# Deeper prefetch of the QKV weight chunks: a fourth buffer for the first two groups, placed in the still-unused third-group part of the q/k region

A Trainium2 kernel in raw Bass, reviewed for correctness before it was run.

## The reference

~~~python
import math
import jax, jax.numpy as jnp
from jax import lax
import numpy as np
D_MODEL = 1024
BATCH = 1
SEQ = 256
DEPTH = 2
DEC_BATCH = 8
DEC_SEQ = 1
PAST_LEN = 2048
PAGE_SIZE = 128
N_HEADS = 16
HEAD_DIM = 64
WINDOWS = (128, 512, 2048)
DILATIONS = (1, 4, 16)
N_DGROUPS = 3
BAND = 128
N_BUCKETS = 32
MAX_DISTANCE = 2048
POOL_WINDOWS = (2, 4, 8, 16)
POOL_CH = D_MODEL // 4
POOL_STATE = max(POOL_WINDOWS) - 1
N_EGROUPS = 4
EXPERTS_PER_GROUP = 4
N_EXPERTS = N_EGROUPS * EXPERTS_PER_GROUP
TOP_K = 2
D_EXPERT = D_MODEL // 2
MOE_BLOCK = 1024
N_ATT = (DEPTH + 1) // 2
N_POOL = DEPTH // 2
RMS_EPS = 1e-6
NEG = -1e30
kernel_name = 'hybrid_dilated_pool_hmoe_step'
def rms_norm(x, g):
    xf = x.astype(jnp.float32)
    y = xf * lax.rsqrt(jnp.mean(xf * xf, axis=-1, keepdims=True) + RMS_EPS) * g.astype(jnp.float32)
    return y.astype(x.dtype)
def t5_bucket(dist):
    max_exact = N_BUCKETS // 2
    df = jnp.maximum(dist, max_exact).astype(jnp.float32)
    large = max_exact + (jnp.log(df / max_exact) / math.log(MAX_DISTANCE / max_exact)
                         * (N_BUCKETS - max_exact)).astype(jnp.int32)
    large = jnp.minimum(large, N_BUCKETS - 1)
    return jnp.where(dist < max_exact, dist, large)
def project_qkv(u, w_qkv, q_gain, k_gain):
    b, t, _ = u.shape
    z = jnp.einsum('btd,df->btf', u, w_qkv).reshape(b, t, N_DGROUPS, 3, N_HEADS, HEAD_DIM)
    q = rms_norm(z[:, :, :, 0], q_gain[:, None, :])
    k = rms_norm(z[:, :, :, 1], k_gain[:, None, :])
    return q, k, z[:, :, :, 2]
def softmax_parts(s, valid):
    s = jnp.where(valid, s, NEG)
    m = jnp.max(s, axis=-1, keepdims=True)
    p = jnp.exp(s - m)
    den = jnp.sum(p, axis=-1)
    return p, den, m[..., 0] + jnp.log(den)
def dilated_band(q, k, v, window, dilation, bias_tab):
    b, s_len, h, e = q.shape
    n_step = window // dilation
    n_sub = -(-s_len // dilation)
    nb = -(-n_sub // BAND)
    lp = nb * BAND
    pad = lp * dilation - s_len
    def to_sub(t):
        t = jnp.pad(t, ((0, 0), (0, pad), (0, 0), (0, 0)))
        return t.reshape(b, lp, dilation, h, e).transpose(0, 2, 1, 3, 4).reshape(b, dilation, nb, BAND, h, e)
    def with_prev(t):
        prev = jnp.pad(t[:, :, :-1], ((0, 0), (0, 0), (1, 0), (0, 0), (0, 0), (0, 0)))
        return jnp.concatenate([prev, t], axis=3)
    def from_sub(t):
        t = t.reshape((b, dilation, lp) + t.shape[4:])
        t = jnp.swapaxes(t, 1, 2)
        return t.reshape((b, lp * dilation) + t.shape[3:])[:, :s_len]
    qs = to_sub(q)
    ks = with_prev(to_sub(k))
    vs = with_prev(to_sub(v))
    qi = jnp.arange(BAND)[:, None]
    kj = jnp.arange(2 * BAND)[None, :]
    step = BAND + qi - kj
    blk = jnp.arange(nb)[:, None, None]
    valid = (step >= 0) & (step <= n_step) & ((blk > 0) | (kj >= BAND))
    bias = bias_tab.astype(jnp.float32)[t5_bucket(jnp.maximum(step, 0) * dilation)]
    sc = jnp.einsum('brnqhe,brnkhe->brnhqk', qs, ks, preferred_element_type=jnp.float32) * (HEAD_DIM ** -0.5)
    sc = sc + jnp.transpose(bias, (2, 0, 1))
    p, den, lse = softmax_parts(sc, valid[:, None])
    o = jnp.einsum('brnhqk,brnkhe->brnqhe', p, vs.astype(jnp.float32)) / jnp.moveaxis(den, 3, 4)[..., None]
    return from_sub(o), from_sub(jnp.moveaxis(lse, 3, 4))
def dilated_gather(q, k_ext, v_ext, buf_len, window, dilation, bias_tab):
    t_new = q.shape[1]
    n_step = window // dilation
    steps = jnp.arange(n_step + 1)
    idx = buf_len + jnp.arange(t_new)[:, None] - steps[None, :] * dilation
    valid = idx >= 0
    idx = jnp.maximum(idx, 0)
    kg = k_ext[:, idx]
    vg = v_ext[:, idx]
    bias = bias_tab.astype(jnp.float32)[t5_bucket(steps * dilation)].T
    sc = jnp.einsum('bthe,btmhe->bhtm', q, kg, preferred_element_type=jnp.float32) * (HEAD_DIM ** -0.5)
    sc = sc + bias[:, None, :]
    p, den, lse = softmax_parts(sc, valid)
    o = jnp.einsum('bhtm,btmhe->bthe', p, vg.astype(jnp.float32)) / jnp.swapaxes(den, 1, 2)[..., None]
    return o, jnp.swapaxes(lse, 1, 2)
def merge_groups(outs, lses):
    w = jax.nn.softmax(jnp.stack(lses), axis=0)
    return jnp.sum(w[..., None] * jnp.stack(outs), axis=0)
def attn_prompt(u, w_qkv, q_gain, k_gain, w_o, rel_bias):
    b, t, _ = u.shape
    q, k, v = project_qkv(u, w_qkv, q_gain, k_gain)
    outs, lses, new_kv = [], [], []
    for g, (win, dil) in enumerate(zip(WINDOWS, DILATIONS)):
        tab = rel_bias[:, g * N_HEADS:(g + 1) * N_HEADS]
        o, l = dilated_band(q[:, :, g], k[:, :, g], v[:, :, g], win, dil, tab)
        outs.append(o)
        lses.append(l)
        keep = min(win, t)
        new_kv.append(jnp.stack([k[:, t - keep:, g], v[:, t - keep:, g]], axis=2))
    o = merge_groups(outs, lses).reshape(b, t, N_HEADS * HEAD_DIM).astype(u.dtype)
    return jnp.einsum('btf,fd->btd', o, w_o), new_kv
def attn_sample(u, bufs, w_qkv, q_gain, k_gain, w_o, rel_bias):
    b, t, _ = u.shape
    q, k, v = project_qkv(u, w_qkv, q_gain, k_gain)
    outs, lses, new_kv = [], [], []
    for g, (win, dil) in enumerate(zip(WINDOWS, DILATIONS)):
        buf = bufs[g]
        buf_len = buf.shape[1]
        k_ext = jnp.concatenate([buf[:, :, 0], k[:, :, g].astype(buf.dtype)], axis=1)
        v_ext = jnp.concatenate([buf[:, :, 1], v[:, :, g].astype(buf.dtype)], axis=1)
        tab = rel_bias[:, g * N_HEADS:(g + 1) * N_HEADS]
        o, l = dilated_gather(q[:, :, g], k_ext, v_ext, buf_len, win, dil, tab)
        outs.append(o)
        lses.append(l)
        new_kv.append(jnp.stack([k_ext[:, -buf_len:], v_ext[:, -buf_len:]], axis=2))
    o = merge_groups(outs, lses).reshape(b, t, N_HEADS * HEAD_DIM).astype(u.dtype)
    return jnp.einsum('btf,fd->btd', o, w_o), new_kv
def pool_mix(u_ext, n_out, w, bias, scale):
    bsz, length, _ = u_ext.shape
    uf = u_ext.astype(jnp.float32)
    cs = jnp.concatenate([jnp.zeros_like(uf[:, :1]), jnp.cumsum(uf, axis=1)], axis=1)
    e = jnp.arange(length - n_out, length)
    parts = []
    for gi, win in enumerate(POOL_WINDOWS):
        sl = slice(gi * POOL_CH, (gi + 1) * POOL_CH)
        cg = cs[:, :, sl]
        total = cg[:, e + 1] - cg[:, jnp.maximum(e + 1 - win, 0)]
        cnt = jnp.minimum(win, e + 1).astype(jnp.float32)
        parts.append(total / cnt[None, :, None] - uf[:, length - n_out:, sl])
    z = jnp.stack(parts, axis=2)
    y = jnp.einsum('bngc,gcf->bngf', z, w.astype(jnp.float32)).reshape(bsz, n_out, D_MODEL)
    y = (y + bias.astype(jnp.float32)) * scale.astype(jnp.float32)
    return y.astype(u_ext.dtype)
def route(u, wgr, bgr, wer, ber):
    uf = u.astype(jnp.float32)
    pg = jax.nn.softmax(uf @ wgr.astype(jnp.float32) + bgr.astype(jnp.float32), axis=-1)
    gi = jnp.argmax(pg, axis=-1)
    gw = jnp.max(pg, axis=-1)
    le = (uf @ wer.astype(jnp.float32) + ber.astype(jnp.float32)).reshape(-1, N_EGROUPS, EXPERTS_PER_GROUP)
    le_sel = jnp.take_along_axis(le, gi[:, None, None], axis=1)[:, 0]
    tv, ti = lax.top_k(le_sel, TOP_K)
    pw = jax.nn.softmax(tv, axis=-1) * gw[:, None]
    eid = gi[:, None] * EXPERTS_PER_GROUP + ti
    return jnp.sum(jax.nn.one_hot(eid, N_EXPERTS, dtype=jnp.float32) * pw[..., None], axis=1)
def moe_ffn(h, g_norm, wgr, bgr, wer, ber, wg, wu, wd):
    b, t, d = h.shape
    n = b * t
    u = rms_norm(h, g_norm).reshape(n, d)
    gates = route(u, wgr, bgr, wer, ber).astype(u.dtype)
    def experts(args):
        ub, gb = args
        a = jnp.einsum('td,edf->tef', ub, wg)
        c = jnp.einsum('td,edf->tef', ub, wu)
        hh = jax.nn.silu(a) * c * gb[:, :, None]
        return jnp.einsum('tef,efd->td', hh, wd)
    if n > MOE_BLOCK and n % MOE_BLOCK == 0:
        out = lax.map(experts, (u.reshape(-1, MOE_BLOCK, d), gates.reshape(-1, MOE_BLOCK, N_EXPERTS))).reshape(n, d)
    else:
        out = experts((u, gates))
    return h + out.reshape(b, t, d).astype(h.dtype)
def setup_inputs(seed: int = 0) -> dict:
    key = jax.random.key(seed)
    ks = jax.random.split(key, 24)
    def nrm(k, shape, s=1.0):
        return s * jax.random.normal(k, shape, jnp.float32)
    def gain(k, shape):
        return 1.0 + 0.02 * jax.random.normal(k, shape, jnp.float32)
    qkv_cols = N_DGROUPS * 3 * N_HEADS * HEAD_DIM
    hd = N_HEADS * HEAD_DIM
    return {
        'x_prompt': nrm(ks[0], (BATCH, SEQ, D_MODEL)),
        'x_sample': nrm(ks[1], (DEC_BATCH, DEC_SEQ, D_MODEL)),
        'cache_kv_w128': nrm(ks[2], (N_ATT, DEC_BATCH, min(WINDOWS[0], PAST_LEN), 2, N_HEADS, HEAD_DIM)),
        'cache_kv_w512': nrm(ks[3], (N_ATT, DEC_BATCH, min(WINDOWS[1], PAST_LEN), 2, N_HEADS, HEAD_DIM)),
        'cache_kv_w2048': nrm(ks[4], (N_ATT, DEC_BATCH, min(WINDOWS[2], PAST_LEN), 2, N_HEADS, HEAD_DIM)),
        'state_pool': nrm(ks[5], (N_POOL, DEC_BATCH, POOL_STATE, D_MODEL)),
        'w_qkv': nrm(ks[6], (N_ATT, D_MODEL, qkv_cols), D_MODEL ** -0.5),
        'q_norm': gain(ks[7], (N_ATT, N_DGROUPS, HEAD_DIM)),
        'k_norm': gain(ks[8], (N_ATT, N_DGROUPS, HEAD_DIM)),
        'w_o': nrm(ks[9], (N_ATT, hd, D_MODEL), hd ** -0.5),
        'rel_bias': nrm(ks[10], (N_BUCKETS, N_DGROUPS * N_HEADS), 0.1),
        'attn_norm': gain(ks[11], (N_ATT, D_MODEL)),
        'pool_norm': gain(ks[12], (N_POOL, D_MODEL)),
        'pool_w': nrm(ks[13], (N_POOL, len(POOL_WINDOWS), POOL_CH, POOL_CH), POOL_CH ** -0.5),
        'pool_b': nrm(ks[14], (N_POOL, D_MODEL), 0.01),
        'pool_scale': gain(ks[15], (N_POOL, D_MODEL)),
        'ffn_norm': gain(ks[16], (DEPTH, D_MODEL)),
        'router_group_w': nrm(ks[17], (DEPTH, D_MODEL, N_EGROUPS), D_MODEL ** -0.5),
        'router_group_b': nrm(ks[18], (DEPTH, N_EGROUPS), 0.01),
        'router_expert_w': nrm(ks[19], (DEPTH, D_MODEL, N_EXPERTS), D_MODEL ** -0.5),
        'router_expert_b': nrm(ks[20], (DEPTH, N_EXPERTS), 0.01),
        'w_gate': nrm(ks[21], (DEPTH, N_EXPERTS, D_MODEL, D_EXPERT), D_MODEL ** -0.5),
        'w_up': nrm(ks[22], (DEPTH, N_EXPERTS, D_MODEL, D_EXPERT), D_MODEL ** -0.5),
        'w_down': nrm(ks[23], (DEPTH, N_EXPERTS, D_EXPERT, D_MODEL), D_EXPERT ** -0.5),
    }
def reference(x_prompt, x_sample, cache_kv_w128, cache_kv_w512, cache_kv_w2048, state_pool,
              w_qkv, q_norm, k_norm, w_o, rel_bias, attn_norm, pool_norm, pool_w, pool_b,
              pool_scale, ffn_norm, router_group_w, router_group_b, router_expert_w,
              router_expert_b, w_gate, w_up, w_down):
    hp, hs = x_prompt, x_sample
    kv_p = [[], [], []]
    kv_s = [[], [], []]
    pool_p, pool_s = [], []
    for i in range(DEPTH):
        if i % 2 == 0:
            a = i // 2
            up = rms_norm(hp, attn_norm[a])
            us = rms_norm(hs, attn_norm[a])
            yp, newp = attn_prompt(up, w_qkv[a], q_norm[a], k_norm[a], w_o[a], rel_bias)
            ys, news = attn_sample(us, (cache_kv_w128[a], cache_kv_w512[a], cache_kv_w2048[a]),
                                   w_qkv[a], q_norm[a], k_norm[a], w_o[a], rel_bias)
            for g in range(N_DGROUPS):
                kv_p[g].append(newp[g])
                kv_s[g].append(news[g])
        else:
            p = i // 2
            up = rms_norm(hp, pool_norm[p])
            us = rms_norm(hs, pool_norm[p])
            yp = pool_mix(up, up.shape[1], pool_w[p], pool_b[p], pool_scale[p])
            pool_p.append(up[:, -POOL_STATE:])
            u_ext = jnp.concatenate([state_pool[p].astype(us.dtype), us], axis=1)
            ys = pool_mix(u_ext, us.shape[1], pool_w[p], pool_b[p], pool_scale[p])
            pool_s.append(u_ext[:, -POOL_STATE:])
        hp = hp + yp
        hs = hs + ys
        hp = moe_ffn(hp, ffn_norm[i], router_group_w[i], router_group_b[i], router_expert_w[i],
                     router_expert_b[i], w_gate[i], w_up[i], w_down[i])
        hs = moe_ffn(hs, ffn_norm[i], router_group_w[i], router_group_b[i], router_expert_w[i],
                     router_expert_b[i], w_gate[i], w_up[i], w_down[i])
    new_kv_w128_prompt = jnp.stack(kv_p[0])
    new_kv_w512_prompt = jnp.stack(kv_p[1])
    new_kv_w2048_prompt = jnp.stack(kv_p[2])
    new_pool_prompt = jnp.stack(pool_p)
    new_kv_w128_sample = jnp.stack(kv_s[0])
    new_kv_w512_sample = jnp.stack(kv_s[1])
    new_kv_w2048_sample = jnp.stack(kv_s[2])
    new_pool_sample = jnp.stack(pool_s)
    return (hp, hs, new_kv_w128_prompt, new_kv_w512_prompt, new_kv_w2048_prompt, new_pool_prompt,
            new_kv_w128_sample, new_kv_w512_sample, new_kv_w2048_sample, new_pool_sample)
_drawn_inputs = setup_inputs
def setup_inputs(seed=0):
    import zlib
    import numpy as np
    out = dict(_drawn_inputs(seed))
    spreads = {}
    factors = {'q_norm': 3.537,
     'k_norm': 3.595,
     'attn_norm': 2.818,
     'pool_b': 4.857,
     'pool_scale': 11.793,
     'router_expert_b': 19.989,
     'pool_norm': 2.909,
     'ffn_norm': 5.045,
     'router_group_b': 8.0}
    for name, (base, spread) in spreads.items():
        noise = np.random.default_rng([zlib.crc32(name.encode()), seed]).standard_normal(out[name].shape)
        drawn = base * np.exp(spread * noise) if base else spread * noise
        out[name] = __import__('jax').numpy.asarray(drawn.astype(out[name].dtype))
    for name, factor in factors.items():
        out[name] = (out[name] * factor).astype(out[name].dtype)
    return out
~~~

## The kernel before

This version passed the check below.

Parts that the change does not touch are left out, as marked.

~~~python
from contextlib import ExitStack
import concourse.bass as bass
from concourse import mybir
ALU = mybir.AluOpType
ACT = mybir.ActivationFunctionType
F32 = mybir.dt.float32
I32 = mybir.dt.int32
AX_X = mybir.AxisListType.X
ds = bass.ds
P = 128
DILATIONS = (1, 4, 16)
WINDOWS = (128, 512, 2048)
POOL_WINDOWS = (2, 4, 8, 16)
NEG = -1e30
RMS_EPS = 1e-6
class Chain:
    def __init__(self, eng, sem):
        self.eng, self.sem, self.base, self.k, self.i, self.per = eng, sem, 0, 0, 0, 0
    def __call__(self, instruction):
        instruction.then_inc(self.sem, 1)
        self.k += 1
        self.eng.wait_ge(self.sem, self.i * self.per + (self.base + self.k))
# ... lines 23 to 29 left out
def build(nc, x_prompt, x_sample, cache_w128, cache_w512, cache_w2048, state_pool, w_qkv, q_norm,
# ... lines 31 to 34 left out
    _, SEQ, D = x_prompt.shape
    NS = x_sample.shape[0]
    T = SEQ + NS
    KT = D // P
    G = len(WINDOWS)
    NB, GH = rel_bias.shape
    H = GH // G
    HD = D // H
    PAIRS = H // 2
    BH = NS * H
    NE = w_gate.shape[1]
    FT = w_gate.shape[3] // P
    NG = router_group_w.shape[2]
    EPG = NE // NG
    NR = NG + NE
    LAYERS = w_gate.shape[0]
    STATE = state_pool.shape[2]
    BV = 3 * P
    CW = 512
    SLOT = KT * CW
    TPC = CW // P
    NZ = 3 * KT
    NQK = 2 * KT
    CHUNKS = G * NZ // TPC
    caches = (cache_w128, cache_w512, cache_w2048)
    kv_p, kv_s = (kv128_p, kv512_p, kv2048_p), (kv128_s, kv512_s, kv2048_s)
    HALF = NS // 2
    CAP = 64
    NP = NE // 2
    MAX_ROUNDS = LAYERS * NP * -(-T // CAP)
    assert SEQ == 2 * P and BH == P and KT * P == D and LAYERS == 2 and NZ // TPC == 6
    v_dram = nc.dram_tensor("v_of_samples", [G, NS, D], F32, kind="Internal").ap()
    bias_dram = nc.dram_tensor("bias_by_distance", [PAIRS, G * BV * 2], F32, kind="Internal").ap()
    with ExitStack() as ctx:
        def sb(name, shape):
            return ctx.enter_context(nc.sbuf_tensor(name, shape, F32))
        def sem(name):
            return ctx.enter_context(nc.semaphore(name))
        ring_lo = sb("ring_lo", [P, 4 * SLOT])
        hT = sb("hT", [P, KT, T])
        uT = sb("uT", [P, KT, T])
        oT = uT
        region_a = sb("region_a", [P, G * 2 * KT * T + 2 * G * D])
        scratch = sb("scratch", [P, 10752])
        ident = sb("ident", [P, P])
        ones = sb("ones", [P, P])
        blockones = sb("blockones", [P, P])
        epsc = sb("epsc", [P, 1])
        NVEC = 6 * KT + 2 * G
        vec_rows = sb("vec_rows", [NVEC, P])
        vecs = sb("vecs", [P, NVEC])
        gains = sb("gains", [P, 2])
        bucket_s = sb("bucket_s", [NB, G, P + 1])
        tab = sb("tab", [NB + 1, GH])
        tabrep = sb("tabrep", [NB, G, NS, H])
        same_batch = sb("same_batch", [BH, NS])
        rank = sb("rank", [P, NE])
        wr = sb("wr", [P, LAYERS, KT, NR])
        brow = sb("brow", [NR, LAYERS])
        rstd = sb("rstd", [P, 2, T])
        small = sb("small", [P, 64])
        tri = sb("tri", [P, P])
        slot_no = sb("slot_no", [P, CAP])
        rounds_f = sb("rounds_f", [P, LAYERS, NP + 1])
        rounds_i = ctx.enter_context(nc.sbuf_tensor("rounds_i", [1, LAYERS * (NP + 1)], I32))
        same_head = sb("same_head", [BH, H])
        def slot(s):
            if s < 4:
                return ring_lo[:, s * SLOT:(s + 1) * SLOT]
            return region_a[:, (s - 4) * SLOT:(s - 3) * SLOT]
        qk = region_a[:, 0:G * 2 * KT * T].rearrange("p (g w k t) -> p g w k t", g=G, w=2, k=KT)
        v_tok = region_a[:, G * 2 * KT * T:].rearrange("p (b g c) -> p b g c", b=2, g=G)
        def cut(start, shape, region=scratch):
            n = 1
            for s in shape:
                n *= s
            assert start + n <= region.shape[1], (start, n)
            names = "abcd"[:len(shape)]
            v = region[:, start:start + n]
            if len(shape) > 1:
                v = v.rearrange(f"p ({' '.join(names)}) -> p {' '.join(names)}",
                                **{c: s for c, s in zip(names, shape)})
            return v
        x_tok = cut(0, (3, D))
        sq = cut(4352, (KT, T))
        bucket_p = cut(6528, (G, BV))
        bias_rows = cut(7680, (G, BV, 2))
        zn = cut(0, (4, T))
        zsq = cut(4 * T, (2, T))
        zr = cut(6 * T, (2, T))
        zri = cut(8 * T, (2, T))
        k_tok = cut(8192, (D,)), cut(3072, (D,))
        s_keys = cut(10240, (G, BH))
# ... lines 128 to 133 left out
        s_rows = rstd[:].rearrange("p a t -> p (a t)")[:, 0:G * (P + 1)].rearrange("p (g k) -> p g k", g=G)
        p_masked = cut(3 * SLOT + 3072, (2, G, BH), ring_lo)
        p_newm = cut(3 * SLOT + 3840, (G, NS), ring_lo)
        p_newT = cut(3 * SLOT + 3864, (BH,), ring_lo)
        q_st = cut(6400, (2, G, SEQ))
        k_st = cut(7936, (2, G, SEQ))
        v_st = cut(0, (2, 2, G * P))
        probs = cut(1536, (2, 9 * P))
        probsT = cut(3840, (2, 9 * P))
        bias_t = ring_lo[:, 3 * SLOT:3 * SLOT + 4 * G * SEQ].rearrange("p (n x t) -> p n x t", n=2, t=2)
        u_tok = cut(0, (3, D))
        u_slots = cut(3072, (KT, P))
# ... lines 146 to 164 left out
        PAD = POOL_WINDOWS[-1]
        A0 = 2 * SLOT
        pw = cut(A0, (KT, D // 4), region_a)
        inv_count = cut(A0 + 2048, (4, SEQ), region_a)
        state = cut(A0 + 3072, (D,), region_a)
        state_sum = cut(A0 + 4096, (4, NS), region_a)
        ext = cut(A0 + 4128, (2, 2, PAD + SEQ), region_a)
        pool_z = cut(A0 + 5216, (KT, T), region_a)
        pool_tok = cut(A0 + 7328, (D,), region_a)
        ybuf = cut(A0 + 8352, (2, T), region_a)
        zs_tmp = cut(A0 + 8880, (2, NS), region_a)
        wide_ext = cut(A0 + 8896, (2, 2, PAD + SEQ), region_a)
        bank = [ctx.enter_context(nc.psum_tensor(f"bank{n}", [P, 512], F32)) for n in range(8)]
        spread_bank = [bank[n] for n in (2, 3, 6, 7)]
        z_bank = [bank[n] for n in (0, 1, 6, 7)]
        pool_bank = [bank[n] for n in (1, 2, 5, 6)]
        x_landed, ident_landed, vecs_landed = sem("x_landed"), sem("ident_landed"), sem("vecs_landed")
        tri_landed = sem("tri_landed")
        bias_parts_landed, consts_landed = sem("bias_parts_landed"), sem("consts_landed")
        cache_copied = sem("cache_copied")
        ring_full = [sem(f"ring_full{n}") for n in range(6)]
        ring_half = [sem(f"ring_half{n}") for n in range(6)]
        dve_own, pool_own = sem("dve_own"), sem("pool_own")
        setup_done, vecs_turned, bias_made = sem("setup_done"), sem("vecs_turned"), sem("bias_made")
        bias_copied, bias_stored = sem("bias_copied"), sem("bias_stored")
        x_turned, h_filled = sem("x_turned"), sem("h_filled")
        squares_ready, sums_ready = sem("squares_ready"), sem("sums_ready")
        root_ready, u_ready = sem("root_ready"), sem("u_ready")
        z_ready, zsq_ready, zsum_ready = sem("z_ready"), sem("zsq_ready"), sem("zsum_ready")
        zroot_ready, zn_ready, zn_kept = sem("zroot_ready"), sem("zn_ready"), sem("zn_kept")
        z_turned, z_stored, tokens_sent = sem("z_turned"), sem("z_stored"), sem("tokens_sent")
        q_rows_landed, q_spread = sem("q_rows_landed"), sem("q_spread")
        k_landed = [sem(f"k_landed{n}") for n in range(4)]
        rows_sent, scored, o_own_ready, o_made = sem("rows_sent"), sem("scored"), sem("o_own_ready"), sem("o_made")
        own_prod_ready, v_new_landed, router_landed = sem("own_prod_ready"), sem("v_new_landed"), sem("router_landed")
        s_turned = sem("s_turned")
        s_rows_ready, s_exp_ready, p_ready = sem("s_rows_ready"), sem("s_exp_ready"), sem("p_ready")
        p_turned, p_keys_ready = sem("p_turned"), sem("p_keys_ready")
        pv_s_ready, sample_done = sem("pv_s_ready"), sem("sample_done")
        qk_staged, v_staged = sem("qk_staged"), sem("v_staged")
        bias_landed = [sem(f"bias_landed{n}") for n in range(2)]
        scores_ready, biased, exps_ready = sem("scores_ready"), sem("biased"), sem("exps_ready")
        probs_ready, pt_ready = sem("probs_ready"), sem("pt_ready")
        pt_copied_dve, pt_copied_act = sem("pt_copied_dve"), sem("pt_copied_act")
# ... lines 209 to 213 left out
        rows_dve, rows_act, slots_turned = sem("rows_dve"), sem("rows_act"), sem("slots_turned")
        first_pick_ready, gate_pick_ready = sem("first_pick_ready"), sem("gate_pick_ready")
        place_made, place_ready, y_half, y_copied = sem("place_made"), sem("place_ready"), sem("y_half"), sem("y_copied")
        spread, spread_added, layer_added = sem("spread"), sem("spread_added"), sem("layer_added")
        logits_made, router_arg, router_exp = sem("logits_made"), sem("router_arg"), sem("router_exp")
        chosen_ready, positions_made = sem("chosen_ready"), sem("positions_made")
        gates_done, ups_done = sem("gates_done"), sem("ups_done")
        silu_ready, hid_rows_ready = sem("silu_ready"), sem("hid_rows_ready")
        hid_turned, hid_ready = sem("hid_turned"), sem("hid_ready")
        pool_landed, state_summed, pooled = sem("pool_landed"), sem("state_summed"), sem("pooled")
        wide_pooled = sem("wide_pooled")
        pool_y_ready, pool_y_added = sem("pool_y_ready"), sem("pool_y_added")
        pool_turned, pool_tok_ready, pool_sent = sem("pool_turned"), sem("pool_tok_ready"), sem("pool_sent")
        y_turned, y_ready, y_sent = sem("y_turned"), sem("y_ready"), sem("y_sent")
        block = ctx.enter_context(nc.Block())
        BIAS_BANK = ((3, 4, 5), (2, 6, 7))
        TILES = G * NZ
        def qk_count(tile):
            return tile // NZ * NQK + tile % NZ
        def tiles_until(count):
            return (count - 1) // NQK * NZ + (count - 1) % NQK + 1
        COPIES = {"first_chunks": 7, "chunk": (3, 3, 3), "last_chunks": 3, "sample_half": (2, 0), "head_pair": (3, 4), "heads_end": 4,
                  "pair_0_early": (2, 1), "pair_0_late": ((2, 2), (2, 1)), "pair": ((1, 0, 0), (1, 0, 1)),
                  "pair_8": ((1, 1, 1, 2), (2, 2, 2, 2), (2, 2, 2, 2)), "pool": 2, "pair_15": ((1, 1), (1, 1), (2, 2))}
        IN_HALVES = 4
        ATTN_G, POOL_G, FFN_G, POOL_B, POOL_S = 0, KT, (2 * KT, 3 * KT), 4 * KT, 5 * KT
        QK_G = 6 * KT
        N_CONSTS = 5 + 2 * LAYERS
        N_ROUTER = 2 * LAYERS
        SENT_PER_G = 4
        RING_KV = CHUNKS // 3
        RING_WO = RING_KV + 2
        qkv_chunks = w_qkv[0].rearrange("(k p) (c n) -> c p k n", p=P, n=CW)
        k_strided = [c[0].rearrange("b (s d) w h e -> b w s d (h e)", d=d)[:, 0, :, 0, :] for c, d in zip(caches, DILATIONS)]
        v_strided = [c[0].rearrange("(b x) (s d) w h e -> x w s b d (h e)", x=2, d=d)[:, 1, :, :, 0, :]
                     for c, d in zip(caches, DILATIONS)]
        expert_w = (w_gate.rearrange("l e (p k) f -> (l e) p k f", p=P),
                    w_up.rearrange("l e (p k) f -> (l e) p k f", p=P),
                    w_down.rearrange("l e (p k) f -> (l e) p k f", p=P))
        SLOTS = ((2, 3, 4), (5, 0, 1))
        FIRST_USES = (RING_WO + 1, RING_WO + 1, RING_WO, 0, 0, 0)
        def by_weight_row(v, n):
            return v.rearrange("t (p k) -> t k p", k=n)
        def norm_sums(pe, n):
            for k in range(KT):
                pe.wait_ge(squares_ready, n * KT + k + 1)
                last = nc.tensor.matmul(bank[7][:, 0:T], ones[:], sq[:, k, :], start=(k == 0), stop=(k == KT - 1))
            last.then_inc(sums_ready, 1)
        def norm_root(act_e, n, h_done, first, per_k=1):
            for k in range(KT):
                act_e.wait_ge(h_done, first + k * per_k)
                nc.scalar.activation(sq[:, k, :], hT[:, k, :], ACT.Square).then_inc(squares_ready, 1)
            act_e.wait_ge(sums_ready, n + 1)
            nc.scalar.activation(rstd[:, 0, :], bank[7][:, 0:T], ACT.Sqrt, bias=epsc[:, 0:1], scale=1.0 / D).then_inc(root_ready, 1)
# ... lines 268 to 285 left out
        def rounds_before(eng, layer, n=0):
            if layer == 0 and n == 0:
                return 0
            at = layer * (NP + 1) + (n if n else -1)
            return eng.value_load(rounds_i[0:1, at:at + 1], min_val=1, max_val=MAX_ROUNDS)
        PIECES = (1, 4, 16)
        moved = []
# ... lines 293 to 297 left out
        def move(eng, g, b, n):
            eng.dma_start(moved[g][0][b, n], moved[g][1][b, n]).then_inc(cache_copied, 16)
        @block.sync
        def _(sp):
            sp.dma_start(x_tok[:, 0:2, :], x_prompt[0].rearrange("(b p) c -> p b c", p=P)).then_inc(x_landed, 16)
            sp.dma_start(x_tok[0:NS, 2, :], x_sample[:, 0, :]).then_inc(x_landed, 16)
            moves_begun = []
            def move_next(count):
                for g, b, n in pieces[len(moves_begun):len(moves_begun) + count]:
                    move(sp, g, b, n)
                    moves_begun.append((g, b, n))
            def move_first_halves(count):
                split = pieces[len(moves_begun):len(moves_begun) + count]
                for g, b, n in split:
                    sp.dma_start(moved[g][0][b, n, 0:8], moved[g][1][b, n, 0:8]).then_inc(cache_copied, 16)
                    moves_begun.append((g, b, n))
                return split
            def move_last_halves(split):
                for g, b, n in split:
                    sp.dma_start(moved[g][0][b, n, 8:16], moved[g][1][b, n, 8:16]).then_inc(cache_copied, 16)
            def chunk(c):
                sp.dma_start(slot(c % 3).rearrange("p (k n) -> p k n", k=KT), qkv_chunks[c]).then_inc(ring_full[c % 3], 16)
            for c in range(2):
                chunk(c)
            sp.wait_ge(bias_parts_landed, 32)
            move_next(2)
            chunk(2)
            move_next(3)
            sp.wait_ge(bias_stored, 16)
            move_next(COPIES["first_chunks"])
            for c in range(3, CHUNKS):
                sp.wait_ge(z_ready, (c - 2) * TPC)
                chunk(c)
                move_next(COPIES["chunk"][c % 3])
            def bias_load(pair):
                b = pair % 2
                sp.dma_start(bias_t[:, b].rearrange("p (g k) t -> p g (k t)", g=G),
                             bass.AP(tensor=bias_dram.tensor, offset=pair * (G * BV * 2),
                                     ap=[[2, P], [2 * BV, G], [1, 2 * SEQ]])).then_inc(bias_landed[b], 16)
            for half in range(2):
                for g in range(G):
                    if half:
                        sp.wait_ge(pv_s_ready, g + 1)
                    else:
                        sp.wait_ge(z_ready, G * NZ - (2 - g) * TPC)
                    sp.dma_start(slot(g).rearrange("p (b c) -> p b c", b=HALF), v_strided[g][half]).then_inc(ring_full[g], 16)
                    if half == 0 and g < 2:
                        move_next(COPIES["last_chunks"])
                if not half:
                    sp.wait_ge(scored, G * NS)
                    for pair in range(2):
                        bias_load(pair)
                move_next(COPIES["sample_half"][half])
            for s in range(2):
                sp.wait_ge(pv_s_ready, G + s + 1)
                sp.dma_start(slot(s).rearrange("p (k n) -> p k n", k=KT // 2),
                             w_o[0].rearrange("(s k p) n -> s p k n", p=P, s=2)[s]).then_inc(ring_full[s], 16)
            sp.wait_ge(pv_s_ready, 2 * G)
            def expert(e, odd, what):
                s = SLOTS[odd][what]
                sp.dma_start(slot(s).rearrange("p (k f) -> p k f", k=FT if what == 2 else KT), expert_w[what][e]).then_inc(ring_full[s], 16)
            def expert_half(e, odd, what, part):
                s, n = SLOTS[odd][what], (FT if what == 2 else KT) // 2
                sp.dma_start(slot(s)[:, part * SLOT // 2:(part + 1) * SLOT // 2].rearrange("p (k f) -> p k f", k=n),
                             expert_w[what][e][:, part * n:(part + 1) * n, :]).then_inc((ring_half, ring_full)[part][s], 16)
            def expert_in_halves(e, odd, what, copies):
                for part in range(2):
                    expert_half(e, odd, what, part)
                    move_next(copies[part])
            expert_in_halves(0, 0, 0, (0, 3))
            for pair in range(2, PAIRS):
                sp.wait_ge(biased, 2 * pair - 2)
                bias_load(pair)
                move_next(COPIES["head_pair"][pair % 2])
            move_next(COPIES["heads_end"])
            sp.wait_ge(biased, H)
            split = move_first_halves(2)
            expert_in_halves(0, 0, 1, COPIES["pair_0_early"])
            sp.wait_ge(qk_staged, PAIRS)
            sp.wait_ge(v_staged, PAIRS)
            expert_in_halves(1, 1, 0, COPIES["pair_0_early"])
            expert_in_halves(0, 0, 2, COPIES["pair_0_early"])
            sp.wait_ge(wo_ready, KT)
            expert_in_halves(1, 1, 1, COPIES["pair_0_late"][0])
            expert_in_halves(1, 1, 2, COPIES["pair_0_late"][1])
            move_last_halves(split)
            def next_pair(pair, rounds, copies):
                for what, used, per in ((0, gates_done, 1), (1, ups_done, 1), (2, y_half, 2)):
                    sp.wait_ge(used, rounds * per)
                    for odd in range(2):
                        expert(pair * 2 + odd, odd, what)
                        if pair == LAYERS * NP - 1:
                            move_next(COPIES["pair_15"][what][odd])
                    if pair < LAYERS * NP - 1:
                        move_next(copies[what])
            def first_pair_of_layer_1(rounds):
                for what, used, per in ((0, gates_done, 1), (1, ups_done, 1), (2, y_half, 2)):
# ... lines 395 to 397 left out
                    for n in range(4):
                        expert_half(NP * 2 + n % 2, n % 2, what, n // 2)
                        move_next(COPIES["pair_8"][what][n])
                move_last_halves(split)
            def rounds_at(layer, p):
                at = layer * (NP + 1) + p
                return sp.value_load(rounds_i[0:1, at:at + 1], min_val=1, max_val=MAX_ROUNDS)
            sp.wait_ge(rounds_ready, 1)
            for p in range(1, NP):
                next_pair(p, rounds_at(0, p), COPIES["pair"][p % 2])
            first_pair_of_layer_1(rounds_at(0, NP))
            move_next(COPIES["pool"])
            sp.wait_ge(rounds_ready, 2)
            for p in range(1, NP):
                next_pair(p + NP, rounds_at(1, p), COPIES["pair"][p % 2])
            move_next(len(pieces) - len(moves_begun))
            sp.wait_ge(y_sent, 48)
            sp.wait_ge(cache_copied, 16 * (len(pieces) + IN_HALVES))
        @block.gpsimd
        def _(pool):
# ... lines 418 to 420 left out
            for g in range(G):
                def load_k(b):
                    pool.dma_start(slot(3)[:, b % 4 * D:(b % 4 + 1) * D], k_strided[g][b]).then_inc(k_landed[b % 4], 16)
                def spread_q(b):
                    at = 32 * (b // 3 + 1)
                    if b in (0, 2):
                        pool.wait_ge(zn_kept, g * NQK + (NQK if b else NQK - 1))
                    if b >= 1:
                        pool.wait_ge(q_spread, g * NS + b)
# ... lines 430 to 433 left out
                for n in range(NQK):
                    pool.wait_ge(zn_ready, g * NZ + n + 1)
                    if n == KT + 7:
                        pool.wait_ge(q_spread, g * NS + 2)
                    nc.gpsimd.tensor_copy(qk[:, g, n // KT, n % KT, :], zn[:, n % 4, :]).then_inc(zn_kept, 1)
                    if n == KT + 3:
                        pool.wait_ge(z_stored, g * NZ + KT)
                        for at in range(0, NS, 3):
                            n_rows = min(3, NS - at)
# ... lines 443 to 448 left out
                for b in range(NS):
# ... lines 450 to 452 left out
                    if b + 4 < NS:
                        load_k(b + 4)
                pool.wait_ge(z_stored, (g + 1) * NZ)
                pool.dma_start(v_dram[g], qkv_s[0:NS, 2, :]).then_inc(rows_sent, 16)
                dst = kv_p[g][0, 0].rearrange("t w h e -> t w (h e)")
                if g == 0:
                    pool.dma_start(dst[:, 0, :], k_tok[1]).then_inc(tokens_sent, 16)
                    for a in range(2):
                        pool.dma_start(dst[a * HD:(a + 1) * HD, 1, :], v_tok[a * HD:(a + 1) * HD, 1, g, :]).then_inc(tokens_sent, 16)
                else:
                    for b in range(2):
                        pool.dma_start(dst[b * P:(b + 1) * P, 0, :], k_tok[b]).then_inc(tokens_sent, 16)
# ... lines 465 to 489 left out
            def carry(place):
                return nc.gpsimd.tensor_tensor(small[:, place:place + 1], epsc[:, 0:1], epsc[:, 0:1], ALU.add)
            def pair_start(layer, p):
                e = p * 2
# ... lines 494 to 496 left out
            def make_pick(i):
                pool.wait_ge(place_made, i + 1)
                carry(57)
                for b in range(3):
                    n = P if b < 2 else NS
                    for e in range(2):
                        last = nc.gpsimd.tensor_scalar(pick_gate[0:n, b, e * CAP:(e + 1) * CAP], slot_no[0:n, :], pair_at[0:n, 0, b, e:e + 1],
                                                       pair_at[0:n, 1, b, e:e + 1], ALU.is_equal, ALU.mult)
                last.then_inc(gate_pick_ready, 1)
                for b in range(3):
                    n = P if b < 2 else NS
                    for e in range(2):
                        last = nc.gpsimd.tensor_scalar(pick[0:n, b, e * CAP:(e + 1) * CAP], slot_no[0:n, :], pair_at[0:n, 0, b, e:e + 1], None, ALU.is_equal)
# ... lines 510 to 538 left out
        def _(ac):
# ... lines 540 to 563 left out
            for i in range(TILES + 4):
                if i < TILES and i % NZ < NQK:
                    ac.wait_ge(z_ready, i + 1)
                    nc.scalar.activation(zsq[:, i % 2, :], z_bank[i % 4][:, 0:T], ACT.Square).then_inc(zsq_ready, 1)
                if 1 <= i <= TILES and (i - 1) % NZ < NQK:
                    q = qk_count(i - 1)
                    ac.wait_ge(zsum_ready, q + 1)
# ... lines 571 to 574 left out
                if i >= 4:
                    n = i - 4
                    g, what, k = n // NZ, n % NZ // KT, n % KT
                    at = slice(k * P, (k + 1) * P)
                    src = bank[4 + n % 2]
                    if n % NZ == 0 and g:
                        ac.wait_ge(q_rows_landed, g * 48)
                    if n % NZ == KT:
# ... lines 583 to 596 left out
            ac.wait_ge(zn_kept, G * NQK)
            ac.wait_ge(z_turned, G * NZ)
            dma(v_new[0:G * NS, :], v_dram.rearrange("g b c -> (g b) c")).then_inc(v_new_landed, 16)
            for layer in range(LAYERS):
# ... lines 601 to 684 left out
        def _(dve):
# ... lines 686 to 712 left out
            for i in range(TILES):
# ... lines 714 to 720 left out
                if n < NQK:
# ... lines 722 to 724 left out
                    vec.scalar_tensor_tensor(out=zn[:, i % 4, :], in0=z_bank[i % 4][:, 0:T], scalar=gains[:, n // KT:n // KT + 1],
                                             in1=zri[:, q % 2, :], op0=ALU.mult, op1=ALU.mult).then_inc(zn_ready, 1)
                else:
                    dve.wait_ge(z_ready, i + 1)
                    vec.tensor_copy(zn[:, i % 4, :], z_bank[i % 4][:, 0:T]).then_inc(zn_ready, 1)
                b = n - (NZ - NS)
                if b >= 0:
                    dve.wait_ge(q_spread, g * NS + b + 1)
                    dve.wait_ge(k_landed[b % 4], g * 32 + 16 * (b // 4 + 1))
                    k_tile = slot(3)[:, b % 4 * D:(b % 4 + 1) * D]
                    chain(vec.tensor_tensor(k_tile, k_tile, q_rep[b % 2][:, :], ALU.mult))
                    vec.tensor_reduce(out=s_keys[:, g, b * H:(b + 1) * H], in_=k_tile.rearrange("p (h e) -> p h e", e=HD),
# ... lines 737 to 813 left out
            def wide(v, n):
                return v.to_broadcast([P, 3, n])
            def router(layer):
                lg, le = logits[:, :, 0:NG], logits[:, :, NG:]
# ... lines 818 to 870 left out
                chain(vec.tensor_scalar(pair_rounds, pair_max, float(CAP), 1.0, ALU.is_gt, ALU.add))
                for full in range(2 * CAP, T, CAP):
                    chain(vec.scalar_tensor_tensor(out=pair_rounds, in0=pair_max, scalar=float(full), in1=pair_rounds, op0=ALU.is_gt, op1=ALU.add))
                rf = rounds_f[:, layer, :]
                chain(vec.tensor_copy(rf[:, 0:1], rounds_f[:, 0, NP:]) if layer else vec.memset(rf[:, 0:1], 0.0))
                for p in range(NP):
                    chain(vec.tensor_tensor(rf[:, p + 1:p + 2], rf[:, p:p + 1], pair_rounds[:, p:p + 1], ALU.add))
# ... lines 878 to 946 left out
            for b in range(3):
                n = P if b < 2 else NS
                for a in range(2):
                    dve.wait_ge(y_turned, 2 * b + a + 1)
                    vec.tensor_copy(y_tok[0:n, b, a * 512:(a + 1) * 512], bank[2 * b + a][0:n, :]).then_inc(y_ready, 1)
        @block.tensor
        def _(pe):
# ... lines 954 to 957 left out
            for k in range(KT):
                if k >= 4:
                    pe.wait_ge(h_filled, k - 3)
                for b in range(2):
                    nc.tensor.transpose(bank[k % 4][:, b * P:(b + 1) * P], x_tok[:, b, k * P:(k + 1) * P], ident[:])
                nc.tensor.transpose(bank[k % 4][:, SEQ:T], x_tok[0:NS, 2, k * P:(k + 1) * P], ident[0:NS, 0:NS]).then_inc(x_turned, 1)
            norm_sums(pe, 0)
            pe.wait_ge(vecs_landed, 16 * (5 + 4 * G))
            nc.tensor.transpose(bank[6][:, 0:NVEC], vec_rows[:], ident[0:NVEC, 0:NVEC]).then_inc(vecs_turned, 1)
            pe.wait_ge(bias_parts_landed, 32)
            pe.wait_ge(u_ready, 1)
            for t in range(2):
                for g in range(G):
                    last = mm(bank[BIAS_BANK[t][g]][0:PAIRS, 0:BV], tab[:, g * H:(g + 1) * H].rearrange("p (a t) -> p a t", t=2)[:, :, t],
                              bucket_p[0:NB + 1, g, :], start=True, stop=True)
            last.then_inc(bias_made, 1)
            for i in range(TILES + 3):
                if i < TILES:
                    g, s = divmod(i, NZ)
                    c = s // TPC
                    if s % TPC == 0:
                        pe.wait_ge(ring_full[c % 3], g * 32 + 16 * (c // 3 + 1))
                    if i >= 4:
                        pe.wait_ge(zn_ready, i - 3)
                    w = slot(c % 3).rearrange("p (k n) -> p k n", k=KT)
                    at = s % TPC * P
                    for k in range(KT):
                        if i == 0:
                            pe.wait_ge(u_ready, k + 1)
                        last = mm(z_bank[i % 4][:, 0:T], w[:, k, at:at + P], uT[:, k, :], start=(k == 0), stop=(k == KT - 1))
                    last.then_inc(z_ready, 1)
                if i == 1:
                    pe.wait_ge(bias_copied, 1)
                if 1 <= i <= TILES and (i - 1) % NZ < NQK:
                    q = qk_count(i - 1)
                    pe.wait_ge(zsq_ready, q + 1)
                    if q >= 2:
                        pe.wait_ge(zroot_ready, q - 1)
                    mm(bank[2 + q % 2][:, 0:T], blockones[:], zsq[:, q % 2, :], start=True, stop=True).then_inc(zsum_ready, 1)
                if i >= 3:
                    n = i - 3
                    pe.wait_ge(zn_ready, n + 1)
                    if n >= 2:
                        pe.wait_ge(z_stored, n - 1)
                    dst = bank[4 + n % 2]
                    if n % NZ >= KT:
                        for b in range(2):
                            nc.tensor.transpose(dst[:, b * P:(b + 1) * P], zn[:, n % 4, b * P:(b + 1) * P], ident[:])
# ... lines 1006 to 1022 left out
            for half in range(2):
                for g in range(G):
                    pe.wait_ge(ring_full[g], 16 * (RING_KV + half + 1))
                    for a in range(2):
                        for b4 in range(HALF):
                            rows = slice(b4 * 2 * H, (b4 + 1) * 2 * H)
                            at = b4 * D + a * 512
                            last = mm(bank[3 + a][rows, :], p_masked[:, half, g, rows], slot(g)[:, at:at + 512],
                                      start=(half == 0 and g == 0), stop=(half == 1 and g == G - 1))
                    last.then_inc(pv_s_ready, 1)
# ... lines 1033 to 1086 left out
            for s in range(2):
                pe.wait_ge(ring_full[s], 16 * (RING_WO + 1))
            for m in range(KT):
                if m >= 2:
                    pe.wait_ge(wo_added, m - 1)
                for f in range(KT):
                    w = slot(f // 4).rearrange("p (k n) -> p k n", k=4)
                    last = mm(bank[m % 2][:, 0:T], w[:, f % 4, m * P:(m + 1) * P], oT[:, f, :], start=(f == 0), stop=(f == KT - 1))
                last.then_inc(wo_ready, 1)
# ... lines 1096 to 1098 left out
            def router(layer, n_norm):
# ... lines 1100 to 1105 left out
                def turn_u(b):
                    n = P if b < 2 else NS
                    for k in range(KT):
                        last = nc.tensor.transpose(bank[2 * b + k // 4][0:n, k % 4 * P:(k % 4 + 1) * P], uT[:, k, b * P:b * P + n], ident[:])
# ... lines 1110 to 1113 left out
                for b in range(3):
                    n = P if b < 2 else NS
                    last = nc.tensor.transpose(bank[7][0:n, b * NR:(b + 1) * NR], logits_T[0:NR, b * P:b * P + n], ident[0:NR, 0:NR])
                last.then_inc(logits_made, 1)
# ... lines 1118 to 1123 left out
                for b in range(3):
                    out = bank[6][0:sizes[b], 64 + b * NE:64 + (b + 1) * NE]
                    for a in range(b + 1):
                        w = tri if a == b else ones
                        mm(out, w[0:sizes[a], 0:sizes[b]], chosen[0:sizes[a], a, :], start=(a == 0), stop=(a == b))
                for a in range(3):
                    last = mm(bank[6][:, 128:128 + NE], ones[0:sizes[a], :], chosen[0:sizes[a], a, :], start=(a == 0), stop=(a == 2))
                last.then_inc(positions_made, 1)
                pe.wait_ge(u_tok_kept, 6 * layer + 6)
            weights = [(slot(a).rearrange("p (k f) -> p k f", k=KT), slot(b).rearrange("p (k f) -> p k f", k=KT),
                        slot(c).rearrange("p (k f) -> p k f", k=FT)) for a, b, c in SLOTS]
            sizes = (P, P, NS)
            def gather(made):
# ... lines 1137 to 1155 left out
            def one_round(q, p, layer):
                def weights_there(s, part):
                    if p == 0 and part == 0:
                        pe.wait_ge(ring_half[s], 16 * (layer + 1))
                    elif (p == 0) == (part == 1):
                        pe.wait_ge(ring_full[s], p * 16 + 16 * (layer * NP + FIRST_USES[s] + 1))
                def both_experts(out, lhs, w, k_tiles, columns):
                    for k in range(k_tiles):
# ... lines 1164 to 1166 left out
                        for e in range(2):
                            rows = slice(e * CAP, (e + 1) * CAP)
                            last = mm(out[rows, :], lhs[:, k, rows], weights[e][w][:, k, columns], start=(k == 0), stop=(k == k_tiles - 1))
                    return last
                now, ahead = q + layer, q + (layer + 1)
                pe.wait_ge(slots_dve, now + 1)
# ... lines 1173 to 1244 left out
def constants():
# ... lines 1246 to 1265 left out
    rank = np.tile(np.concatenate([16 - np.arange(16), np.arange(64)]).astype(np.float32), (P, 1))
    rank = np.concatenate([rank, np.tile(np.eye(16, dtype=np.float32), (ns, 1))], 1)
# ... lines 1268 to 1276 left out
_INS = ['x_prompt', 'x_sample', 'cache_kv_w128', 'cache_kv_w512', 'cache_kv_w2048', 'state_pool', 'w_qkv', 'q_norm',
        'k_norm', 'w_o', 'rel_bias', 'attn_norm', 'pool_norm', 'pool_w', 'pool_b', 'pool_scale', 'ffn_norm',
        'router_group_w', 'router_group_b', 'router_expert_w', 'router_expert_b', 'w_gate', 'w_up', 'w_down']
_OUTS = [(1, 256, 1024), (8, 1, 1024), (1, 1, 128, 2, 16, 64), (1, 1, 256, 2, 16, 64), (1, 1, 256, 2, 16, 64),
         (1, 1, 15, 1024), (1, 8, 128, 2, 16, 64), (1, 8, 512, 2, 16, 64), (1, 8, 2048, 2, 16, 64), (1, 8, 15, 1024)]
def kernel(**inputs):
# ... lines 1283 to 1289 left out
    for name, a in given:
        arrays[f"in_{name}_dram"] = a
        args.append(nc.dram_tensor(f"in_{name}_dram", a.shape, _mybir.dt.from_np(a.dtype), kind="ExternalInput").ap())
    for i, shape in enumerate(_OUTS):
        args.append(nc.dram_tensor(f"out_{i}_dram", shape, _mybir.dt.float32, kind="ExternalOutput").ap())
# ... lines 1295 to 1298 left out
~~~

## The change

The QKV projection streams 18 weight chunks through three slots, so each load can begin only two chunks ahead of its use. The third group's part of `qk` is idle until that group is projected. The change lends it out as a fourth buffer, `extra`, for the first 12 chunks and falls back to three slots for the last six. A helper `chunk_place` gives the buffer, semaphore and use count for each chunk, and the ring offsets and cache-copy schedule are adjusted to match.

~~~diff
--- before.py
+++ after.py
@@ -55,8 +55,9 @@
     TPC = CW // P
     NZ = 3 * KT
     NQK = 2 * KT
     CHUNKS = G * NZ // TPC
+    EARLY = (G - 1) * NZ // TPC
     caches = (cache_w128, cache_w512, cache_w2048)
     kv_p, kv_s = (kv128_p, kv512_p, kv2048_p), (kv128_s, kv512_s, kv2048_s)
     HALF = NS // 2
     CAP = 64
@@ -102,8 +103,9 @@
             if s < 4:
                 return ring_lo[:, s * SLOT:(s + 1) * SLOT]
             return region_a[:, (s - 4) * SLOT:(s - 3) * SLOT]
         qk = region_a[:, 0:G * 2 * KT * T].rearrange("p (g w k t) -> p g w k t", g=G, w=2, k=KT)
+        extra = region_a[:, (G - 1) * 2 * KT * T:(G - 1) * 2 * KT * T + SLOT]
         v_tok = region_a[:, G * 2 * KT * T:].rearrange("p (b g c) -> p b g c", b=2, g=G)
         def cut(start, shape, region=scratch):
             n = 1
             for s in shape:
@@ -183,8 +185,9 @@
         bias_parts_landed, consts_landed = sem("bias_parts_landed"), sem("consts_landed")
         cache_copied = sem("cache_copied")
         ring_full = [sem(f"ring_full{n}") for n in range(6)]
         ring_half = [sem(f"ring_half{n}") for n in range(6)]
+        extra_full = sem("extra_full")
         dve_own, pool_own = sem("dve_own"), sem("pool_own")
         setup_done, vecs_turned, bias_made = sem("setup_done"), sem("vecs_turned"), sem("bias_made")
         bias_copied, bias_stored = sem("bias_copied"), sem("bias_stored")
         x_turned, h_filled = sem("x_turned"), sem("h_filled")
@@ -231,19 +234,25 @@
         def qk_count(tile):
             return tile // NZ * NQK + tile % NZ
         def tiles_until(count):
             return (count - 1) // NQK * NZ + (count - 1) % NQK + 1
-        COPIES = {"first_chunks": 7, "chunk": (3, 3, 3), "last_chunks": 3, "sample_half": (2, 0), "head_pair": (3, 4), "heads_end": 4,
+        COPIES = {"first_chunks": 10, "chunk": (3, 3, 3), "last_chunks": 3, "sample_half": (2, 0), "head_pair": (3, 4), "heads_end": 4,
                   "pair_0_early": (2, 1), "pair_0_late": ((2, 2), (2, 1)), "pair": ((1, 0, 0), (1, 0, 1)),
                   "pair_8": ((1, 1, 1, 2), (2, 2, 2, 2), (2, 2, 2, 2)), "pool": 2, "pair_15": ((1, 1), (1, 1), (2, 2))}
         IN_HALVES = 4
         ATTN_G, POOL_G, FFN_G, POOL_B, POOL_S = 0, KT, (2 * KT, 3 * KT), 4 * KT, 5 * KT
         QK_G = 6 * KT
         N_CONSTS = 5 + 2 * LAYERS
         N_ROUTER = 2 * LAYERS
         SENT_PER_G = 4
-        RING_KV = CHUNKS // 3
+        RING_KV = EARLY // 4 + 2
         RING_WO = RING_KV + 2
+        def chunk_place(c):
+            if c >= EARLY:
+                return slot(c % 3), ring_full[c % 3], EARLY // 4 + (c - EARLY) // 3 + 1
+            if c % 4 == 3:
+                return extra, extra_full, c // 4 + 1
+            return slot(c % 4), ring_full[c % 4], c // 4 + 1
         qkv_chunks = w_qkv[0].rearrange("(k p) (c n) -> c p k n", p=P, n=CW)
         k_strided = [c[0].rearrange("b (s d) w h e -> b w s d (h e)", d=d)[:, 0, :, 0, :] for c, d in zip(caches, DILATIONS)]
         v_strided = [c[0].rearrange("(b x) (s d) w h e -> x w s b d (h e)", x=2, d=d)[:, 1, :, :, 0, :]
                      for c, d in zip(caches, DILATIONS)]
@@ -315,19 +324,22 @@
             def move_last_halves(split):
                 for g, b, n in split:
                     sp.dma_start(moved[g][0][b, n, 8:16], moved[g][1][b, n, 8:16]).then_inc(cache_copied, 16)
             def chunk(c):
-                sp.dma_start(slot(c % 3).rearrange("p (k n) -> p k n", k=KT), qkv_chunks[c]).then_inc(ring_full[c % 3], 16)
+                w, full, _ = chunk_place(c)
+                sp.dma_start(w.rearrange("p (k n) -> p k n", k=KT), qkv_chunks[c]).then_inc(full, 16)
             for c in range(2):
                 chunk(c)
             sp.wait_ge(bias_parts_landed, 32)
             move_next(2)
             chunk(2)
-            move_next(3)
+            move_next(2)
+            chunk(3)
+            move_next(1)
             sp.wait_ge(bias_stored, 16)
             move_next(COPIES["first_chunks"])
-            for c in range(3, CHUNKS):
-                sp.wait_ge(z_ready, (c - 2) * TPC)
+            for c in range(4, CHUNKS):
+                sp.wait_ge(z_ready, (c - (3 if c < EARLY + 3 else 2)) * TPC)
                 chunk(c)
                 move_next(COPIES["chunk"][c % 3])
             def bias_load(pair):
                 b = pair % 2
@@ -975,12 +987,13 @@
                 if i < TILES:
                     g, s = divmod(i, NZ)
                     c = s // TPC
                     if s % TPC == 0:
-                        pe.wait_ge(ring_full[c % 3], g * 32 + 16 * (c // 3 + 1))
+                        w, full, count = chunk_place(c)
+                        pe.wait_ge(full, 16 * count)
+                        w = w.rearrange("p (k n) -> p k n", k=KT)
                     if i >= 4:
                         pe.wait_ge(zn_ready, i - 3)
-                    w = slot(c % 3).rearrange("p (k n) -> p k n", k=KT)
                     at = s % TPC * P
                     for k in range(KT):
                         if i == 0:
                             pe.wait_ge(u_ready, k + 1)
~~~

## The check

The check is the build for the chip, then a run in the instruction-level simulator with its race detector on. The run must end, and the outputs must be finite and agree with the reference within bounds. The ways it can end:

A. it passes
B. a data race: two accesses to the same memory (SBUF, PSUM or DRAM) that nothing orders, a PSUM bank conflict among them
C. a semaphore race: a wait that different increments can meet, or an increment or clear that is not ordered with a wait and can change what the wait sees
D. deadlock or hang: instructions wait on each other for ever, whether the build finds the cycle, the simulator stops, or the run times out
E. NaN or inf turns up in an output or on the way
F. wrong values: finite, but they differ from the reference by more than the check allows
G. a read of memory that was never written or still holds another tile's data, or an access out of bounds
H. the build refuses the kernel: no space, an operand or instruction that the hardware rules do not allow, or a check of the builder such as low-precision accumulation
I. the chip stops the program with an error

## The review, before the run

**Space.** `extra` starts at 2·2·KT·T = 8448 in `region_a` and is SLOT = 4096 long, so it ends at 12544. `v_tok` starts at 12672. Slots 4 and 5 cover 0 to 8191. There is no overlap.

**Lifetime of `extra`.** Global chunks 3, 7 and 11 belong there. Chunk 11 should be read at tiles 44–47. GpSimd writes `qk[:, 2, ...]` only after `zn_ready` reaches 49, which follows tile 48 on the in-order PE. The intended plan is sound.

**SP side, global chunk numbers.** `for c in range(4, CHUNKS)` waits for `z_ready` ≥ (c−3)·4 up to c = 14, then (c−2)·4.
- Chunk 4 replaces chunk 0 in slot 0 after 4 tiles.
- Chunk 8 replaces chunk 4 after 20 tiles.
- Chunk 12 replaces chunk 8 after 36 tiles.
- Chunk 13 replaces chunk 9 after 40 tiles, and chunk 14 replaces chunk 10 after 44.
- Chunk 15 replaces chunk 12 after 52 tiles.

Each wait covers the last intended reader.

**Ring totals.** Slot 0 takes chunks 0, 4, 8, 12 and 15. Slots 1 and 2 also take five each. `RING_KV = EARLY // 4 + 2` = 5, so the later waits for V, `w_o` and experts stay consistent.

**Cache copies.** Before: 2+3+7+15·3 = 57 moves by the end of the loop. After: 2+2+1+10+14·3 = 57. The total is unchanged.

**PE side: the place that deserves the least trust.** The loop still has `g, s = divmod(i, NZ)` and `c = s // TPC`. With NZ = 24 and TPC = 4, `c` runs 0 to 5 and restarts in every group. The old wait was correct with that local number because it added `g * 32`, and because six chunks per group is a multiple of three slots, so `c % 3` matched. The new code passes the same local `c` to `chunk_place`, which expects the global number that SP uses. The group offset is gone.

Group 0 works, since local and global agree: slots 0, 1, 2, `extra`, 0, 1 with counts 1, 1, 1, 1, 2, 2.

Group 1 starts at i = 24 and should use global chunk 6, in slot 2 at count 2. `chunk_place(0)` gives slot 0 and count 1, so PE executes `pe.wait_ge(full, 16 * count)` as `ring_full[0] >= 16`. Chunk 0 met that long ago.

SP issues chunk 8 into slot 0 once `z_ready` reaches 20. Chunk 8's completion takes `ring_full[0]` to 48, and PE no longer waits for 48 anywhere in this loop. The matmuls of tiles 24–27 read slot 0 while that DMA may be writing it. The earlier wait for 32 at tile 16 covers only chunk 4, so nothing orders the pair.

The pattern repeats. Tiles 28–31 read slot 1 against chunk 9, issued at `z_ready` 24. Tiles 32–35 read slot 2 against chunk 10. Tiles 36–39 read `extra` against chunk 11. In group 2, tiles 60–63 read `extra` while GpSimd's `tensor_copy` fills `qk[:, 2, ...]` over it.

The DMA page of the Trainium skill says data has landed only once the full completion increment has arrived. Here the awaited count belongs to an earlier load.

**Other outcomes.** The weights are also wrong: group 1 would multiply by chunks 4 or 8 instead of 6. That would spoil the outputs, but they are compared after the run, while the race detector acts during it. No hang follows, because PE's waits are all already met and SP's `z_ready` counts keep advancing. All buffers have been written, so there is no NaN or unwritten read. The stale waits are on monotone counts already passed, so a semaphore race is less apt than a data race. Shapes and names build: `w` is set at every s % 4 == 0 before use.

Chances: A 2%, B 87%, C 3%, D 1%, E 1%, F 5%, G 1%, H 0%, I 0%.

Forecast: B

## The result

The version failed with a data race.

~~~text
RaceCondition: Single-core race (core 0)
READ(ring_lo) without proper synchronization with prior op WRITE(ring_lo) that updates ring_full0 to 48, but this READ only waited on ring_full0 >= 32. The prior op is SDMA packets on HWDGE queue of SP (qSPDynamicHW) engines 0,1,2,3,4,5,6,7,8,9,10,11,12,13,14,15 (#37 on engine 0).
Prior Instruction I-96 :  SP DMACopy wait:S[z_ready]>=20 out=[dt.float32@ring_lo_set:[[16384, 128], [512, 8], [1, 512]]] in=[dt.float32@in_w_qkv_dram_set+4096:[[9216, 128], [1179648, 8], [1, 512]]] queue=qSPDynamicHW mode=Copy oob_is_err=True cce_op=AluOpType.bypass single_packet=False ant_dge_precooked=True  update:S[ring_full0]+=16
Current Instruction I-3882 :  PE Matmult wait:S[zn_ready]>=21 out=[dt.float32@bank0_set:[[512, 128], [1, 264]]] in=[dt.float32@uT_set:[[2112, 128], [1, 264]], dt.float32@ring_lo_set:[[16384, 128], [1, 128]]] start_tensor_calc=True stop_tensor_calc=False tile_size=(128, 128) tile_position=(0, 0) 
~~~

## The repair

A later version passed the same check. Against the failing version:

~~~diff
--- before.py
+++ after.py
@@ -982,19 +982,19 @@
                 for g in range(G):
                     last = mm(bank[BIAS_BANK[t][g]][0:PAIRS, 0:BV], tab[:, g * H:(g + 1) * H].rearrange("p (a t) -> p a t", t=2)[:, :, t],
                               bucket_p[0:NB + 1, g, :], start=True, stop=True)
             last.then_inc(bias_made, 1)
             for i in range(TILES + 3):
                 if i < TILES:
                     g, s = divmod(i, NZ)
                     c = s // TPC
                     if s % TPC == 0:
-                        w, full, count = chunk_place(c)
+                        w, full, count = chunk_place(i // TPC)
                         pe.wait_ge(full, 16 * count)
                         w = w.rearrange("p (k n) -> p k n", k=KT)
                     if i >= 4:
                         pe.wait_ge(zn_ready, i - 3)
                     at = s % TPC * P
                     for k in range(KT):
                         if i == 0:
                             pe.wait_ge(u_ready, k + 1)
                         last = mm(z_bank[i % 4][:, 0:T], w[:, k, at:at + P], uT[:, k, :], start=(k == 0), stop=(k == KT - 1))
~~~

## Why

**Fault.** SP and PE number the weight chunks differently. SP runs `for c in range(4, CHUNKS)` and calls `chunk_place(c)` with a number from 0 to 17 over the whole projection. PE keeps `g, s = divmod(i, NZ)` and `c = s // TPC`, so its `c` runs from 0 to 5 and restarts in each group of 24 tiles. It passes that local number on: `w, full, count = chunk_place(c)`.

The removed line `pe.wait_ge(ring_full[c % 3], g * 32 + 16 * (c // 3 + 1))` put the group back with `g * 32`. The slot `c % 3` was also right, because six chunks per group is two full turns of three slots. With four buffers neither property holds, and the new call has no group term.

**Arithmetic of the message.** The matmul waits `S[zn_ready]>=21`. That wait is `i - 3`, so i = 24, the first tile of group 1. It writes `bank0`, which is `z_bank[24 % 4]`, with `start_tensor_calc=True`, so it is the k = 0 matmul. It reads `ring_lo` with no offset printed, which is slot 0.

Here `chunk_place(0)` gives slot 0 and count 1, a wait for 16. PE had already waited for 32 at tile 16, for chunk 4, so the tool reports `ring_full0 >= 32` as the most that PE has seen.

The prior write reads `w_qkv` at offset 4096 = 8 · 512, which is chunk 8. Its wait `S[z_ready]>=20` is (8 − 3) · 4. Slot 0 receives chunks 0, 4 and 8, so chunk 8 brings `ring_full0` to 48. PE does not wait for 48 before this matmul, so nothing orders the write before the read.

The buffer is wrong as well as the count. Tile 24 needs chunk 6, which SP put in slot 2 at count 2. Slot 0 holds chunk 4, chunk 8 or part of each.

**Repair.** One line changes: `w, full, count = chunk_place(i // TPC)`. At i = 24 this gives chunk 6, slot 2 and a wait for 32 on `ring_full[2]`.

It is a cure. Both engines now call the same function with the same number, so buffer, semaphore and count agree for all 18 chunks. Slot 0 has counts 1 to 5 for chunks 0, 4, 8, 12 and 15. Slots 1 and 2 also end at 5, and `extra` has counts 1 to 3 for chunks 3, 7 and 11. The last read of `extra` becomes tiles 44–47, before GpSimd fills group 2's part of `qk`.

Raising only the count awaited at tile 24 to 48, still on slot 0, would leave PE multiplying by chunk 8 in place of chunk 6 (not run).

The two versions differ in no other line. The placement of `extra`, `RING_KV`, SP's `z_ready` waits and the `COPIES` numbers stand unchanged in the version that passed, so they did not cause this failure.

**Not settled.** The run stopped at the first race. It does not show whether chunk 8 had landed by tile 24. The later conflicts that follow from the code, such as tiles 60–63 reading `extra` while GpSimd writes over it, were not run. Nor was the size of the error in the outputs.

## On a chip

By the code, the fault would do harm on a chip: in tiles 24–47 and 60–71 PE takes weights from buffers that do not hold the chunk it needs, so all of group 1's q, k and v come out wrong even when no load overlaps the read. In tiles 48–59 local and global numbers lead to the same slot, and only the awaited count is stale. Where one does overlap, the DMA page of the Trainium skill says that only the full completion increment shows that the data has landed, and PE does not wait for that load's increment before the read. No run on a chip is shown.

## The review in hindsight

The review named the fault, the letter and the very pair of accesses that the tool reported. The deciding step was to set PE's `c = s // TPC` beside SP's `for c in range(4, CHUNKS)` and to see that `chunk_place` gets a local number from one and a global number from the other.

It then worked group 1 through: tile 24, slot 0, the stale wait for 16, the earlier wait for 32 at tile 16, and chunk 8 issued at `z_ready` 20 and taking `ring_full[0]` to 48. All of these numbers stand in the tool message or follow from the code.

It also explained why the old wait had been correct, through `g * 32` and through six chunks being a multiple of three slots. That is the property the change removed. Its reason for putting the race before wrong values, that outputs are compared only after the run, held.

The parts it called safe are unchanged in the version that passed.

## What to carry to other kernels

When a change moves buffer, semaphore and count into one helper that two engines call, check that both pass the same kind of index, and work out the first call after each inner counter restarts. A local index can pick the right buffer only because the number of uses per group is a multiple of the ring depth; with six uses per group, changing the depth from 3 to 4 ends that. A wait for a count that an earlier load has already reached does not order the load in flight, so for each read compare the awaited count with the count that the filling load will produce.
